# A change to a kernel

A Trainium2 kernel in raw Bass. Each change is traced through the code before it is run; then its result is given, and at the end why.

## The inputs

From the reference program:

~~~python
D_MODEL = 1024
BATCH = 1
SEQ = 256
DEPTH = 1
PLE_DIM = 256
CONV_WIDTH = D_MODEL // 2
CONV_HEADS = 8
CONV_K = 3
SGU_WIDTH = D_MODEL // 2
SGU_HEADS = 8
SGU_HEAD_DIM = SGU_WIDTH // SGU_HEADS
CHUNK = 128
MIX_WIDTH = CONV_WIDTH + SGU_WIDTH
IN_PROJ_WIDTH = 3 * CONV_WIDTH + 2 * SGU_WIDTH
N_GROUPS = 4
EXPERTS_PER_GROUP = 8
TOP_K_INNER = 2
D_EXPERT = D_MODEL // 2
EPS = 1e-6
CHUNK_2 = 64
CONV_DIM = D_MODEL // 2
CONV_WIDTH_2 = 31
N_HEADS = 8
HEAD_DIM = 64
ATT_DIM = N_HEADS * HEAD_DIM
QBLOCK = 128
D_FF = ((8 * D_MODEL + 3 * 256 - 1) // (3 * 256)) * 256
IN_COLS = 2 * CONV_DIM + 3 * ATT_DIM + 2 * D_MODEL
_drawn_inputs = setup_inputs
def setup_inputs(seed=0):
    out = dict(first_inputs(seed))
    for name, value in second_inputs(seed + 1).items():
        if name != "x":
            out[name + "_2"] = value
    return out
def setup_inputs(seed=0):
    import zlib
    import numpy as np
    out = dict(_drawn_inputs(seed))
    spreads = {}
    factors = {'b_group': 2.791,
     'b_router': 3.754,
     'g_ple': 6.17,
     'conv_ln_b_2': 5.093,
     'b_conv_branch_2': 2.992}
    for name, (base, spread) in spreads.items():
        noise = np.random.default_rng([zlib.crc32(name.encode()), seed]).standard_normal(out[name].shape)
        drawn = base * np.exp(spread * noise) if base else spread * noise
        out[name] = __import__('jax').numpy.asarray(drawn.astype(out[name].dtype))
    for name, factor in factors.items():
        out[name] = (out[name] * factor).astype(out[name].dtype)
    return out
~~~

## The kernel

This version passes the check below. Parts that the changes do not touch are left out, as marked.

~~~python
from contextlib import ExitStack
import numpy as np
import concourse.bass as bass
from concourse import mybir
F32 = mybir.dt.float32
I32 = mybir.dt.int32
ALU = mybir.AluOpType
ACT = mybir.ActivationFunctionType
AX = mybir.AxisListType.X
T = 256
D = 1024
NE = 32
CAP = 64
NP = NE // 2
EPS = 1e-6
RING = 8
SLOT = 4096
C_ID, C_U, C_TRI, C_NM, C_IOTA, C_IX = 0, 128, 256, 384, 768, 832
N_CST = 840
VEC = {}
_at = 0
for _n, _w in (("g_mix", 8), ("w_conv", 12), ("g_sgu", 4), ("g_ffn", 8), ("g_ple", 8), ("g_final", 8),
# ... lines 23 to 26 left out
N_VEC = _at
def moe_order():
    return [(k, 2 * q + r) for q in range(NP) for k in "gud" for r in range(2)]
def stream():
    out = [("in1", i) for i in range(5)] + [("out1", i) for i in range(2)] + [("pproj", 0)]
    out += moe_order()
    out += [("pgate", i) for i in range(2)] + [("in2", i) for i in range(9)]
    out += [("cb", 0), ("ab", 0)] + [("out2", i) for i in range(2)]
    out += [("fup", i) for i in range(11)] + [("fdn", i) for i in range(6)]
    return out
def build(nc, dr, out_ap):
    ctx = ExitStack()
    with ctx:
        def sem(name):
            return ctx.enter_context(nc.semaphore(name))
        ring = ctx.enter_context(nc.sbuf_tensor("ring", [128, RING, SLOT], F32))
        cst = ctx.enter_context(nc.sbuf_tensor("cst", [128, N_CST], F32))
        vec = ctx.enter_context(nc.sbuf_tensor("vec", [128, N_VEC], F32))
        wr = ctx.enter_context(nc.sbuf_tensor("wr", [128, 8, 36], F32))
        ones = ctx.enter_context(nc.sbuf_tensor("ones", [128, 3, 128], F32))
        flag = ctx.enter_context(nc.sbuf_tensor("flag", [128, 1], I32))
        eps = ctx.enter_context(nc.sbuf_tensor("eps", [128, 1], F32))
        NAR = 18688
        arena = ctx.enter_context(nc.sbuf_tensor("arena", [128, NAR], F32))
        ps = [ctx.enter_context(nc.psum_tensor(f"ps{i}", [128, 512], F32)) for i in range(8)]
        def A(at, *shape):
            n = 1
            for s in shape:
                n *= s
            assert at + n <= NAR, (at, n)
            v = arena[:, at:at + n]
            if len(shape) == 2:
                v = v.rearrange("p (a b) -> p a b", a=shape[0])
            elif len(shape) == 3:
                v = v.rearrange("p (a b c) -> p a b c", a=shape[0], b=shape[1])
            return v
        names = ("pe", "dve", "act", "pool", "sp")
        queue = {n: [] for n in names}
        done_sem = {n: sem("done_" + n) for n in names}
        count = {n: 0 for n in names}
        seen = {n: {} for n in names}
        def wait(eng, toks):
            for tok in toks:
                s, v = tok
                if seen[eng].get(id(s), 0) < v:
                    seen[eng][id(s)] = v
                    queue[eng].append(lambda e, s=s, v=v: e.wait_ge(s, v))
        def op(eng, fn, *toks):
            wait(eng, toks)
            count[eng] += 1
            s = done_sem[eng]
            queue[eng].append(lambda e: fn(e).then_inc(s, 1))
            return (s, count[eng])
        def last(eng):
            return (done_sem[eng], count[eng])
        def all_last():
            return [last(n) for n in ("pe", "dve", "act") if count[n]]
        def load(eng, dst, src, s, *toks):
            wait(eng, toks)
            queue[eng].append(lambda e: e.dma_start(dst, src).then_inc(s, 16))
            return (s, 16)
        def mms(lst, *toks):
            wait("pe", toks)
            for o, l, r, a, z in lst[:-1]:
                queue["pe"].append(lambda e, o=o, l=l, r=r, a=a, z=z: e.matmul(
                    o, l, r, start=a, stop=z, skip_group_check=True))
            o, l, r, a, z = lst[-1]
            return op("pe", lambda e: e.matmul(o, l, r, start=a, stop=z, skip_group_check=True))
        def tts(lst, ident, *toks):
            wait("pe", toks)
            for o, i in lst[:-1]:
                queue["pe"].append(lambda e, o=o, i=i: e.transpose(o, i, ident))
            o, i = lst[-1]
            return op("pe", lambda e: e.transpose(o, i, ident))
        bank_free = [[] for _ in range(8)]
        def tt(o, a, b, f, *toks, eng="dve"):
            return op(eng, lambda e: e.tensor_tensor(o, a, b, f), *toks)
        def ts(o, a, s1, s2, f0, f1, *toks, eng="dve"):
            if f1 is None:
                return op(eng, lambda e: e.tensor_scalar(o, a, s1, s2, f0), *toks)
            return op(eng, lambda e: e.tensor_scalar(o, a, s1, s2, f0, f1), *toks)
        def stt(o, a, s, b, f0, f1, *toks):
            return op("dve", lambda e: e.scalar_tensor_tensor(out=o, in0=a, scalar=s, in1=b, op0=f0, op1=f1), *toks)
        def act(o, a, f, *toks, **kw):
            return op("act", lambda e: e.activation(o, a, f, **kw), *toks)
        def red(o, a, f, *toks):
            return op("dve", lambda e: e.tensor_reduce(o, a, AX, f), *toks)
        M, ADD, SUB, MAX = ALU.mult, ALU.add, ALU.subtract, ALU.max
        order = stream()
        index = {k: i for i, k in enumerate(order)}
        ring_sem = [sem(f"ring{i}") for i in range(RING)]
        freed = {}
        def slot(key):
            i = index[key]
            return ring[:, i % RING, :], (ring_sem[i % RING], 16 * (i // RING + 1))
        def free(key, tok):
            freed[index[key]] = tok
        ident = cst[:, C_ID:C_ID + 128]
        U = cst[:, C_U:C_U + 128]
        tri = cst[:, C_TRI:C_TRI + 128]
        nm = cst[:, C_NM:C_NM + 384]
        iota = cst[:, C_IOTA:C_IOTA + CAP]
        ix8 = cst[:, C_IX:C_IX + 8]
        one, inv1024, inv512 = ones[:, 0, :], ones[:, 1, :], ones[:, 2, :]
        def vcol(name, i):
            return vec[:, VEC[name] + i:VEC[name] + i + 1]
        XT = A(0, 8, 256)
        XK = A(2048, 2, 1024)
        H1 = A(4096, 8, 256)
        MIX = A(6144, 8, 256)
        PP = A(8192, 8, 256)
        SQ = A(10240, 8, 256)
        o = 12288
        VG = A(o, 2, 512)
        UG = A(o + 1024, 4, 256)
        Z = A(o + 2048, 4, 258)
        CR = A(o + 3080, 4, 256)
        PT = A(o + 4104, 2, 256)
        R1B = A(o + 4616, 256)
        BB = A(o + 4872, 4, 128)
        SM = A(o + 5384, 720)
        WS = PP
        t_xT = load("act", XT, dr["xT"], sem("l_xT"))
        t_vec = load("act", vec[:], dr["vec"], sem("l_vec"))
        t_xk = load("act", XK, dr["x"], sem("l_xk"))
        t_cst = load("act", cst[:], dr["cst"], sem("l_cst"))
        t_wr = load("act", wr[:], dr["wr"], sem("l_wr"))
        t_ws = load("act", WS[:, 0:4, :].rearrange("p a b -> p (a b)"), dr["wsT"], sem("l_ws"))
        s_bb = sem("l_bb")
        load("act", BB[0:64], dr["b_sp"][0:1, :, :].partition_broadcast(64), s_bb)
        load("act", BB[64:128], dr["b_sp"][1:2, :, :].partition_broadcast(64), s_bb)
        t_bb = (s_bb, 32)
        t_pT = load("act", PT, dr["pT"], sem("l_pT"))
        LB = SM[:, 0:36]
        t_lb = load("act", LB, dr["lbias"].partition_broadcast(128), sem("l_lb"))
        t_eps = op("dve", lambda e: e.memset(eps[:], EPS))
        op("dve", lambda e: e.memset(ones[:, 0, :], 1.0))
        op("dve", lambda e: e.memset(ones[:, 1, :], 1.0 / 1024))
        t_ones = op("dve", lambda e: e.memset(ones[:, 2, :], 1.0 / 512))
        t_zpad = op("dve", lambda e: e.memset(Z[:, :, 0:2], 0.0))
        def scale_cols(dst, src, name, *toks):
            return [ts(dst[:, c, :], src[:, c, :], vcol(name, c), None, M, None, *toks) for c in range(8)]
        def squares(dst, src, toks):
            return [act(dst[:, c, :], src[:, c, :], ACT.Square, toks[c]) for c in range(len(toks))]
        def mean_pe(bank, at, src, w, toks):
            n = len(toks)
            wait("pe", bank_free[bank])
            for c in range(n):
                tok = mms([(ps[bank][:, at:at + 256], w, src[:, c, :], c == 0, c == n - 1)], toks[c])
            return tok
        def rsqrt(dst, src, *toks):
            a = act(dst, src, ACT.Sqrt, t_eps, *toks, bias=eps[:, 0:1])
            return op("dve", lambda e: e.reciprocal(dst, dst), a)
        XG = SQ
        t_xg = scale_cols(XG, XT, "g_mix", t_xT, t_vec)
        SQ0 = MIX
        t_sq = squares(SQ0, XT, [t_xT] * 8)
        RT = SM[:, 40:42]
# ... lines 185 to 191 left out
        for i in range(2):
# ... lines 193 to 195 left out
            if i == 0:
                wait("pe", [t_ones])
                t_m = mean_pe(2, 0, SQ0, inv1024, t_sq)
        free(("in1", 0), t_v[1])
# ... lines 200 to 202 left out
        VS = SM[:, 42:44]
        VM = SM[:, 44:46]
        t_g = []
        for i in range(2):
            t_g.append(act(VG[:, i, :], ps[i][:, :], ACT.Gelu_apprx_tanh, t_v[i], t_rt, scale=RT[:, i:i + 1],
                           accum_out=VS[:, i:i + 1]))
            bank_free[i] = [t_g[i]]
        t = ts(VM, VS, -1.0 / 512, None, M, None, t_g[1])
        t_xc = [ts(VG[:, i, :], VG[:, i, :], VM[:, i:i + 1], None, ADD, None, t, t_g[i]) for i in range(2)]
        VV = SM[:, 46:48]
        for i in range(2):
            t = act(SM[:, 200:712], VG[:, i, :], ACT.Square, t_xc[i], last("act"), accum_out=VV[:, i:i + 1])
        t = ts(VV, VV, 1.0 / 512, None, M, None, t)
        t = rsqrt(VV, VV, t)
        t_vn = [ts(VG[:, i, :], VG[:, i, :], VV[:, i:i + 1], None, M, None, t) for i in range(2)]
        def project(key, n_out, src, t_src, evac, banks, c_n=8, at=0):
            w, t_w = slot(key)
            w = w.rearrange("p (c n) -> p c n", c=c_n)
            for j in range(n_out):
                b = banks[j % len(banks)]
                wait("pe", bank_free[b])
                for c in range(c_n):
                    tok = mms([(ps[b][:, 0:256], w[:, c, at + j * 128:at + j * 128 + 128], src[:, c, :],
                                c == 0, c == c_n - 1)], t_w, t_src[c])
                bank_free[b] = evac(j, ps[b][:, 0:256], tok)
            return tok
        t_u = []
        def ev_u(j, p, tok):
            t_u.append(act(UG[:, j, :], p, ACT.Gelu_apprx_tanh, tok))
            return [t_u[-1]]
        free(("in1", 1), project(("in1", 1), 4, H1, t_h1, ev_u, [3, 4, 5, 6]))
        t_c = []
        def ev_c(j, p, tok):
            t_c.append(act(CR[:, j, :], p, ACT.Copy, tok))
            return [t_c[-1]]
        free(("in1", 2), project(("in1", 2), 4, H1, t_h1, ev_c, [0, 1, 2, 7]))
        t_cv = []
        def ev_x(j, p, tok):
            z = Z[:, j, 2:258]
            a = tt(z, p, CR[:, j, :], M, tok, t_c[j], t_zpad)
            k = ts(CR[:, j, :], z, vcol("w_conv", 8 + j), None, M, None, a)
            k = stt(CR[:, j, :], Z[:, j, 1:257], vcol("w_conv", 4 + j), CR[:, j, :], M, ADD, k)
            t_cv.append(stt(CR[:, j, :], Z[:, j, 0:256], vcol("w_conv", j), CR[:, j, :], M, ADD, k))
            return [a]
        free(("in1", 3), project(("in1", 3), 4, H1, t_h1, ev_x, [3, 4, 5, 6]))
        t_mix = []
        def ev_b(j, p, tok):
            t_mix.append(tt(MIX[:, j, :], p, CR[:, j, :], M, tok, t_cv[j], t_m))
            return [t_mix[-1]]
        free(("in1", 4), project(("in1", 4), 4, H1, t_h1, ev_b, [0, 1, 2, 7]))
        wsv = WS[:, 0:4, :].rearrange("p a (h t) -> p (a h) t", h=2)
        t_msk = op("pool", lambda e: e.affine_select(
            out=wsv, in_=wsv, compare_op=ALU.is_ge, fill=0.0, base=0, pattern=[[0, 8], [1, 128]],
            channel_multiplier=-1), t_ws)
        t_s = []
        for j in range(4):
            b = 3 + j
            wait("pe", bank_free[b] + [t_msk] + t_vn)
            lst = []
            for hh in range(2):
# ... lines 263 to 267 left out
            mx = MIX[:, 4 + j, :].rearrange("p (i t) -> p i t", i=2)
            k = None
            for i in range(2):
                k = stt(mx[:, i, :], ps[b][:, i * 128:i * 128 + 128], vcol("g_sgu", j), BB[:, j, :], M, ADD, tok, t_bb,
# ... lines 272 to 275 left out
        for n in range(2):
            w, t_w = slot(("out1", n))
            w = w.rearrange("p (c n) -> p c n", c=8)
            for i in range(2):
                b = [0, 1, 2, 7][2 * n + i]
                wait("pe", bank_free[b])
                for c in range(8):
                    tok = mms([(ps[b][:, :], MIX[:, c, i * 128:i * 128 + 128], w[:, c, :], c == 0, c == 7)],
# ... lines 284 to 290 left out
        for i in range(2):
            t = act(SQ[:, 0:4, :].rearrange("p a b -> p (a b)"), XK[:, i, :], ACT.Square, t_x1a, last("act"), last("pe"),
                    scale=1.0 / 32, accum_out=R2[:, i:i + 1])
        t_r2 = rsqrt(R2, R2, t)
        t_wrg = None
        for c in range(8):
            t_wrg = ts(wr[:, c, :], wr[:, c, :], vcol("g_ffn", c), None, M, None, t_wr)
        t_xT1 = []
        for q in range(4):
            b = 3 + q
            tok = tts([(ps[b][:, (cc * 2 + i) * 128:(cc * 2 + i) * 128 + 128],
                        XK[:, i, (2 * q + cc) * 128:(2 * q + cc) * 128 + 128]) for cc in range(2) for i in range(2)],
                      ident, t_x1a, t_cst, *bank_free[b])
            dst = XT[:, 2 * q:2 * q + 2, :].rearrange("p a b -> p (a b)")
            if q % 2:
                k = act(dst, ps[b][:, :], ACT.Copy, tok)
            else:
                k = op("dve", lambda e, dst=dst, b=b: e.tensor_copy(dst, ps[b][:, :]), tok)
            bank_free[b] = [k]
            t_xT1 += [k, k]
        wait("pe", [t_wrg] + bank_free[0] + bank_free[1])
        for i in range(2):
            for c in range(8):
# ... lines 314 to 322 left out
        for j in range(8):
            b = [2, 7, 3, 4][j % 4]
            tok = mms([(ps[b][:, 0:256], w[:, c, j * 128:j * 128 + 128], PT[:, c, :], c == 0, c == 1)
                       for c in range(2)], t_w, t_pT, *bank_free[b])
            k = act(PP[:, j, :], ps[b][:, 0:256], ACT.Copy, tok, last("pe"))
            bank_free[b] = [k]
            t_pp.append(k)
        free(("pproj", 0), tok)
        q = [50]
        def small(n):
            v = SM[:, q[0]:q[0] + n]
            q[0] += n
            assert q[0] <= 720
            return v
        LG = small(72).rearrange("p (i n) -> p i n", i=2)
# ... lines 338 to 340 left out
        GL = LG[:, :, 0:4]
        EL = LG[:, :, 4:36].rearrange("p i (g e) -> p i g e", g=4)
        def first_max(src, n, t):
            mx = small(2)
            eq = small(2 * n).rearrange("p (i n) -> p i n", i=2)
            mn = small(2)
            t = red(mx, src, ALU.max, t)
            tm = t
            t = tt(eq, src, mx.unsqueeze(2).to_broadcast([128, 2, n]), ALU.is_equal, t)
            t = tt(eq, eq, ix8[:, 0:n].unsqueeze(1).to_broadcast([128, 2, n]), M, t, t_cst)
            t = red(mn, eq, ALU.min, t)
            t = tt(eq, ix8[:, 0:n].unsqueeze(1).to_broadcast([128, 2, n]), mn.unsqueeze(2).to_broadcast([128, 2, n]),
                   ALU.is_equal, t)
            return mx, eq, tm, t
        gm, goh, tm, t_goh = first_max(GL, 4, t)
        ngm = small(2)
        t = ts(ngm, gm, -1.0, None, M, None, tm)
        gex = small(8).rearrange("p (i n) -> p i n", i=2)
        gs = small(2)
        for i in range(2):
            t_gs = act(gex[:, i, :], GL[:, i, :], ACT.Exp, t, bias=ngm[:, i:i + 1], accum_out=gs[:, i:i + 1])
        em = small(64).rearrange("p (i g e) -> p i g e", i=2, g=4)
        t = None
        for i in range(2):
            t = tt(em[:, i], EL[:, i], goh[:, i, :].unsqueeze(2).to_broadcast([128, 4, 8]), M, t_goh)
        es = small(16).rearrange("p (i e) -> p i e", i=2)
        for i in range(2):
            tr = red(es[:, i, :], em[:, i].rearrange("p g e -> p e g"), ALU.add, t)
        v1, oh1, _, t1 = first_max(es, 8, tr)
        e2 = small(16).rearrange("p (i e) -> p i e", i=2)
        t = stt(e2, oh1, -1e30, es, M, ADD, t1)
        v2, oh2, _, t2 = first_max(e2, 8, t)
        dv = small(2)
        t = tt(dv, v2, v1, SUB, t2)
        ex = small(2)
        t_ex = act(ex, dv, ACT.Exp, t)
        den = small(2)
        t = ts(den, ex, 1.0, None, ADD, None, t_ex)
        t = tt(den, den, gs, M, t, t_gs)
        w1 = small(2)
        t = op("dve", lambda e: e.reciprocal(w1, den), t)
        w2 = small(2)
        t = tt(w2, w1, ex, M, t)
        inn = small(16).rearrange("p (i e) -> p i e", i=2)
        inb = small(16).rearrange("p (i e) -> p i e", i=2)
        for i in range(2):
            k = ts(inn[:, i, :], oh1[:, i, :], w1[:, i:i + 1], None, M, None, t)
        for i in range(2):
            t = stt(inn[:, i, :], oh2[:, i, :], w2[:, i:i + 1], inn[:, i, :], M, ADD, k)
        k = tt(inb, oh1, oh2, ADD, t2)
        comb = small(64).rearrange("p (i g e) -> p i g e", i=2, g=4)
        mask = small(64).rearrange("p (i g e) -> p i g e", i=2, g=4)
        for i in range(2):
            gb = goh[:, i, :].unsqueeze(2).to_broadcast([128, 4, 8])
            t_mk = tt(mask[:, i], inb[:, i, :].unsqueeze(1).to_broadcast([128, 4, 8]), gb, M, k)
            t_cb = tt(comb[:, i], inn[:, i, :].unsqueeze(1).to_broadcast([128, 4, 8]), gb, M, t)
        mk = mask.rearrange("p i g e -> p i (g e)")
        cb = comb.rearrange("p i g e -> p i (g e)")
        wait("pe", bank_free[0] + bank_free[1] + [t_mk])
        t_pos = mms([(ps[0][:, 0:32], U, mk[:, 0, :], True, True),
                     (ps[0][:, 32:64], U, mk[:, 1, :], True, False),
                     (ps[0][:, 32:64], one, mk[:, 0, :], False, True),
                     (ps[0][:, 64:96], one, mk[:, 0, :], True, False),
                     (ps[0][:, 64:96], one, mk[:, 1, :], False, True)])
        pos = small(64).rearrange("p (i e) -> p i e", i=2)
        t = stt(pos, ps[0][:, 0:64].rearrange("p (i e) -> p i e", i=2), 1.0, mk, ADD, M, t_pos)
        t_ps = ts(pos, pos, -1.0, None, ADD, None, t)
        cm = small(1)
        t = red(cm, ps[0][:, 64:96], ALU.max, t_pos)
        bank_free[0] = [t]
        t_flag = ts(flag[:], cm, float(CAP), None, ALU.is_gt, None, t)
        o = 12288
        YS = A(2048, 1024)
        SB = [A(o + 256 * k, 2, 2, CAP) for k in range(2)]
        SC = A(o + 512, 2, 2, CAP)
        SCT = [A(o + 768 + 256 * k, 256) for k in range(2)]
        SG = A(o + 1280, 512)
        HD = A(o + 1792, 512)
        HT = A(o + 2304, 4, 128)
        HC = [A(6144 + 1024 * k, 8, 2 * CAP) for k in range(2)]
        assert o + 2816 <= o + 4104
        fence = all_last()
        for n in ("dve", "act", "pe"):
            wait(n, fence)
        t_hc, t_sct, t_gat, t_gu, t_scat, t_ys, t_htr, t_dn, t_ht = ({} for _ in range(9))
        t_ctr = {}
        def after(d, k):
            return [d[k]] if k in d else []
        def gather(q):
            k = q % 2
            e0 = 2 * q
            for i in range(2):
                io = iota.unsqueeze(1).to_broadcast([128, 2, CAP])
                pb = pos[:, i, e0:e0 + 2].unsqueeze(2).to_broadcast([128, 2, CAP])
                t = tt(SB[k][:, i], io, pb, ALU.is_equal, t_ps, *after(t_gat, q - 2))
            for i in range(2):
                c2 = cb[:, i, e0:e0 + 2].unsqueeze(2).to_broadcast([128, 2, CAP])
                tc = tt(SC[:, i], SB[k][:, i], c2, M, t, t_cb, *after(t_ctr, q - 1))
            for z in range(2):
                bk = 2 + z
                lst = []
                for c in range(4):
                    for i in range(2):
                        lst.append((ps[bk][:, c * 128:c * 128 + 128],
                                    x1h[:, i, (4 * z + c) * 128:(4 * z + c) * 128 + 128],
                                    SB[k][:, i].rearrange("p e s -> p (e s)"), i == 0, i == 1))
                tok = mms(lst, t, *t_x1h, *bank_free[bk])
                g = vec[:, VEC["g_ffn"] + 4 * z:VEC["g_ffn"] + 4 * z + 4].unsqueeze(2).to_broadcast([128, 4, 128])
                t_hc[q] = tt(HC[k][:, 4 * z:4 * z + 4, :], ps[bk][:, :].rearrange("p (c s) -> p c s", c=4), g,
                             M, tok, *after(t_gu, q - 2))
                bank_free[bk] = [t_hc[q]]
            t_gat[q] = tok
            t_ctr[q] = tts([(ps[4][:, i * 128:i * 128 + 128], SC[:, i].rearrange("p e s -> p (e s)"))
                            for i in range(2)], ident, tc, *bank_free[4])
            t_sct[q] = act(SCT[k], ps[4][:, 0:256], ACT.Copy, t_ctr[q], *after(t_scat, q - 2))
            bank_free[4] = [t_sct[q]]
        def gate_up(q):
            hc = HC[q % 2]
            for bk, key in ((0, "g"), (1, "u")):
                ws = [slot((key, 2 * q + r)) for r in range(2)]
                wv = [w_.rearrange("p (c n) -> p c n", c=8) for w_, _ in ws]
                lst = [(ps[bk][64 * r:64 * r + 64, :], hc[:, c, 64 * r:64 * r + 64], wv[r][:, c, :], c == 0, c == 7)
                       for c in range(8) for r in range(2)]
                tok = mms(lst, ws[0][1], ws[1][1], t_hc[q], *bank_free[bk])
                free((key, 2 * q), tok)
                free((key, 2 * q + 1), tok)
                if key == "g":
                    s = act(SG, ps[0][:, :], ACT.Silu, tok, *after(t_h, q - 1))
                    bank_free[0] = [s]
            t_gu[q] = tok
            t_h[q] = tt(HD, ps[1][:, :], SG, M, s, tok, *after(t_htr, q - 1))
            bank_free[1] = [t_h[q]]
        t_h = {}
        def down(q):
            t_htr[q] = tts([(ps[4][:, f * 128:f * 128 + 128], HD[:, f * 128:f * 128 + 128]) for f in range(4)], ident,
                           t_h[q], *bank_free[4])
            t_ht[q] = act(HT.rearrange("p a b -> p (a b)"), ps[4][:, :], ACT.Copy, t_htr[q], *after(t_dn, q - 1))
            bank_free[4] = [t_ht[q]]
            ws = [slot(("d", 2 * q + r)) for r in range(2)]
            wv = [w_.rearrange("p (c n) -> p c n", c=4) for w_, _ in ws]
            t_ys[q] = []
            for n in range(2):
                bk = 5 + n
                lst = [(ps[bk][64 * r:64 * r + 64, :], HT[:, f, 64 * r:64 * r + 64],
                        wv[r][:, f, n * 512:n * 512 + 512], f == 0, f == 3) for f in range(4) for r in range(2)]
                tok = mms(lst, ws[0][1], ws[1][1], t_ht[q], *bank_free[bk])
                k = act(YS[:, n * 512:n * 512 + 512], ps[bk][:, :], ACT.Copy, tok, *after(t_scat, q - 1))
                bank_free[bk] = [k]
                t_ys[q].append(k)
            free(("d", 2 * q), tok)
            free(("d", 2 * q + 1), tok)
            t_dn[q] = tok
        t_acc = {j: t_xT1[2 * j] for j in range(4)}
        def scatter(q):
            for z in range(4):
                bk = [7, 5, 6, 7][z]
                tok = mms([(ps[bk][:, y * 256:y * 256 + 256], YS[:, (2 * z + y) * 128:(2 * z + y) * 128 + 128],
                            SCT[q % 2], True, True) for y in range(2)], t_ys[q][z // 2], t_sct[q], *bank_free[bk])
                x = XT[:, 2 * z:2 * z + 2, :].rearrange("p a b -> p (a b)")
                t_acc[z] = tt(x, x, ps[bk][:, :], ADD, tok, t_acc[z])
                bank_free[bk] = [t_acc[z]]
            t_scat[q] = tok
        gather(0)
        for q in range(NP):
            gate_up(q)
            if q:
                scatter(q - 1)
            if q + 1 < NP:
                gather(q + 1)
            down(q)
        scatter(NP - 1)
        fence = all_last()
        HO = A(10240, 8, 256)
        WG = [A(2048 + 1024 * k, 8, 128) for k in range(2)]
        OH = A(6144, 4, 256)
        WD = A(6144 + 1024, 4, 128)
        OS = A(6144 + 1536, 256)
        CO = A(o, 2, 32)
        COT = A(o + 64, 256)
        s_over = {n: sem("over_" + n) for n in ("pe", "dve", "act", "dma")}
        over = {n: [] for n in names}
        ocnt = {n: 0 for n in s_over}
        def oop(eng, fn, *toks):
            for s, v in toks:
                over[eng].append(lambda e, s=s, v=v: e.wait_ge(s, v))
            ocnt[eng] += 1
            over[eng].append(lambda e: fn(e).then_inc(s_over[eng], 1))
            return (s_over[eng], ocnt[eng])
        def oload(dst, src, *toks):
            for s, v in toks:
                over["pool"].append(lambda e, s=s, v=v: e.wait_ge(s, v))
            ocnt["dma"] += 16
            over["pool"].append(lambda e: e.dma_start(dst, src).then_inc(s_over["dma"], 16))
            return (s_over["dma"], ocnt["dma"])
        def omm(lst, *toks):
            for s, v in toks:
                over["pe"].append(lambda e, s=s, v=v: e.wait_ge(s, v))
            for o_, l, r, a, z in lst[:-1]:
                over["pe"].append(lambda e, o_=o_, l=l, r=r, a=a, z=z: e.matmul(
                    o_, l, r, start=a, stop=z, skip_group_check=True))
            o_, l, r, a, z = lst[-1]
            return oop("pe", lambda e: e.matmul(o_, l, r, start=a, stop=z, skip_group_check=True))
        t = None
        for c in range(8):
            for i in range(2):
                tp = oop("pe", lambda e, c=c, i=i: e.transpose(
                    ps[0][:, i * 128:i * 128 + 128], x1h[:, i, c * 128:c * 128 + 128], ident), *([t] if t else []))
            t = oop("dve", lambda e, c=c: e.tensor_scalar(HO[:, c, :], ps[0][:, 0:256], vcol("g_ffn", c), None, M), tp)
        k = oop("dve", lambda e: e.tensor_scalar(CO, pos, float(CAP) - 0.5, None, ALU.is_ge))
        k = oop("dve", lambda e: e.tensor_tensor(CO, CO, cb, M), k)
        for i in range(2):
            tp = oop("pe", lambda e, i=i: e.transpose(ps[0][0:32, i * 128:i * 128 + 128], CO[:, i, :], ident), k, t)
        t_ready = oop("dve", lambda e: e.tensor_copy(COT[0:32, :], ps[0][0:32, 0:256]), tp)
        t_od = t_ready
        t_wfree = t_dfree = None
        for x in range(NE):
            tb = omm([(ps[1][:, 0:256], ident[0:32, x:x + 1].to_broadcast([32, 128]), COT[0:32, :], True, True)],
                     t_od, t_ready)
            for j in range(4):
                tl = None
                for z, key in enumerate(("g", "u")):
                    src = dr["moe"][index[(key, x)] - 8].rearrange("p (c n) -> p c n", c=8)[:, :, j * 128:j * 128 + 128]
                    tl = oload(WG[z], src, *([t_wfree] if t_wfree else []))
                for z in range(2):
                    tp = omm([(ps[2 + z][:, 0:256], WG[z][:, c, :], HO[:, c, :], c == 0, c == 7) for c in range(8)],
                             tl, t_od, tb)
                t_wfree = tp
                ta = oop("act", lambda e: e.activation(OS, ps[2][:, 0:256], ACT.Silu), tp, t_od)
                t_od = oop("dve", lambda e: e.tensor_tensor(OS, OS, ps[3][:, 0:256], M), ta)
                t_od = oop("dve", lambda e, j=j: e.tensor_tensor(OH[:, j, :], OS, ps[1][:, 0:256], M), t_od)
            t_hd = t_od
            for j in range(8):
                src = dr["moe"][index[("d", x)] - 8].rearrange("p (f n) -> p f n", f=4)[:, :, j * 128:j * 128 + 128]
                tl = oload(WD, src, *([t_dfree] if t_dfree else []))
                tp = omm([(ps[4][:, 0:256], WD[:, f, :], OH[:, f, :], f == 0, f == 3) for f in range(4)], tl, t_od)
                t_dfree = tp
                t_od = oop("dve", lambda e, j=j: e.tensor_tensor(XT[:, j, :], XT[:, j, :], ps[4][:, 0:256], ADD), tp)
        def guard(eng):
            wait(eng, fence + [t_flag])
            def emit(e, eng=eng):
                v = e.value_load(flag[0:1, 0:1], min_val=0, max_val=1)
                with e.If(v > 0):
                    for f in over[eng]:
                        f(e)
                    e.wait_ge(*t_od)
            queue[eng].append(emit)
        t_moe = [t_acc[q] for q in range(4)]
        for eng in ("pe", "dve", "act", "pool"):
            guard(eng)
        XG = A(4096, 8, 256)
        SQ = A(6144, 8, 256)
        RB = A(o + 512, 4, 256)
        XN = A(2048, 8, 256)
        TM = A(o + 1536, 4, 256)
        t_xg = scale_cols(XG, XT, "g_ple", *t_moe)
        t_sq = squares(SQ, XT, [t_moe[c // 2] for c in range(8)])
        w, t_w = slot(("pgate", 0))
        t_p = []
        t_xn, t_g3, t_sq1, t_sq2 = [], [], [], []
        XN2 = A(8192, 8, 256)
        banks = [0, 1, 2, 3, 4, 5, 6]
        def ple_out(j):
            b, tok = t_p[j]
            k = j % 4
            a = tt(TM[:, k, :], ps[b][:, 0:256], RB[:, 0, :], M, tok, t_r3, *([t_xn[j - 4]] if j >= 4 else []))
            bank_free[b] = [a]
            a = act(TM[:, k, :], TM[:, k, :], ACT.Sigmoid, a)
            a = tt(TM[:, k, :], TM[:, k, :], PP[:, j, :], M, a, t_pp[j])
            a = tt(XT[:, j, :], XT[:, j, :], TM[:, k, :], ADD, a)
            t_xn.append(a)
            g = ts(XN[:, j, :], XT[:, j, :], vcol("g_final", j), None, M, None, a)
            t_g3.append(g)
            t_sq1.append(act(SQ[:, j, :], XT[:, j, :], ACT.Square, a, t_m))
            t_sq2.append(act(XN2[:, j, :], XN[:, j, :], ACT.Square, g))
        for j in range(8):
            if j == 1:
                t_m = mean_pe(7, 0, SQ, inv1024, t_sq)
                t_r3 = rsqrt(RB[:, 0, :], ps[7][:, 0:256], t_m)
                bank_free[7] = [t_r3]
            w, t_w = slot(("pgate", j // 4))
            w = w.rearrange("p (c n) -> p c n", c=8)
            b = banks[j % 7]
            wait("pe", bank_free[b])
            for c in range(8):
                tok = mms([(ps[b][:, 0:256], w[:, c, (j % 4) * 128:(j % 4) * 128 + 128], XG[:, c, :], c == 0, c == 7)],
# ... lines 626 to 644 left out
        SGC = A(2048, 8, 256)
        SGA = A(4096, 8, 256)
        CU = A(10240, 4, 286)
        CA = A(8192, 4, 256)
        QT = A(8192 + 1024, 4, 256)
        KT = A(o + 2560, 4, 256)
        VT = A(o + 3584, 2, 512)
        ZM = A(11384, 2, 384)
        o2 = o + 4608
        AB = A(o2, 2, 384)
        AT = A(o2 + 768, 4, 256)
        assert 11384 + 768 <= o
        GS = KT
        t_gs = []
        def ev_gs(j, p, tok):
            t_gs.append(act(GS[:, j, :], p, ACT.Sigmoid, tok))
            return [t_gs[-1]]
        free(("in2", 0), project(("in2", 0), 4, H5, t_h5, ev_gs, [0, 1, 2, 3]))
        t_cpad = op("dve", lambda e: e.memset(CU[:, :, 0:30], 0.0))
        t_glu = []
        def ev_glu(j, p, tok):
            t_glu.append(tt(CU[:, j, 30:286], p, GS[:, j, :], M, tok, t_gs[j]))
            return [t_glu[-1]]
# ... lines 668 to 670 left out
        def tap(j, k):
            src = CU[:, j, k:k + 256]
            wv = vec[:, VEC["dw_w"] + 4 * k + j:VEC["dw_w"] + 4 * k + j + 1]
            if k == 0:
                t_tap[j] = ts(CA[:, j, :], src, wv, vcol("dw_b", j), M, ADD, t_glu[j], t_cpad, t_m2)
            else:
                t_tap[j] = stt(CA[:, j, :], src, wv, CA[:, j, :], M, ADD, t_tap[j])
        for k in range(31):
            for j in range(4):
                taps.append((j, k))
        def some_taps(n):
            for _ in range(min(n, len(taps))):
                tap(*taps.pop(0))
        t_q, t_k, t_vv = [], [], []
        def ev_q(j, p, tok):
            t_q.append(act(QT[:, j, :], p, ACT.Copy, tok, t_m2))
            return [t_q[-1]]
        def ev_k(j, p, tok):
            t_k.append(act(KT[:, j, :], p, ACT.Copy, tok, t_glu[3]))
            return [t_k[-1]]
# ... lines 691 to 704 left out
        def scores(h):
# ... lines 706 to 711 left out
            k = h % 2
            old = [t_c2[h - 2]] if h >= 2 else []
            t_zm[h] = stt(ZM[:, k, :], ps[b][:, 0:384], 0.125, nm, M, ADD, tok, *old)
            bank_free[b] = [t_zm[h]]
            old = [t_av[h - 2]] if h >= 2 else []
            x = AB[:, k, :]
            a = act(x, ZM[:, k, :], ACT.Abs, t_zm[h], *old)
# ... lines 719 to 721 left out
        def suffix(h, t_p):
            b = 4 + h % 2
            k = h % 2
            x = AB[:, k, :]
            tok = mms([(ps[b][:, 0:256], tri, x[:, 0:256], True, False),
                       (ps[b][:, 128:256], one, x[:, 256:384], False, True),
                       (ps[b][:, 256:384], tri, x[:, 256:384], True, True)], t_p, *bank_free[b])
            a = tt(x, ZM[:, k, :], ps[b][:, 0:384], SUB, tok)
            t_c2[h] = a
            bank_free[b] = [a]
            return act(x, x, ACT.Exp, a)
        t_attT = [None] * 4
        def values(h, t_a):
            b = 6 + (h // 2) % 2
            r = 64 * (h % 2)
            x = AB[:, h % 2, :]
            tok = mms([(ps[b][r:r + 64, 0:256], VT[:, 0, h * 64:h * 64 + 64], x[:, 0:256], True, False),
                       (ps[b][r:r + 64, 128:256], VT[:, 1, h * 64:h * 64 + 64], x[:, 256:384], False, True)],
                      t_a, *t_vv, *(bank_free[b] if h % 2 == 0 else []))
            t_av[h] = tok
            if h % 2:
                j = h // 2
                t_attT[j] = act(AT[:, j, :], ps[b][:, 0:256], ACT.Copy, tok)
                bank_free[b] = [t_attT[j]]
# ... lines 746 to 748 left out
        def gates(n, half):
            key = G0[n]
            w, t_w = slot(key)
            w = w.rearrange("p (c n) -> p c n", c=8)
            dst = SGC if n < 2 else SGA
            for j in (2 * half, 2 * half + 1):
                b = j % 2
                tok = mms([(ps[b][:, 0:256], w[:, c, j * 128:j * 128 + 128], H5[:, c, :], c == 0, c == 7)
                           for c in range(8)], t_w, *bank_free[b])
                jj = 4 * (n % 2) + j
                t_sg[n // 2, jj] = act(dst[:, jj, :], ps[b][:, 0:256], ACT.Sigmoid, tok, t_x4[7], t_h5[7])
                bank_free[b] = [t_sg[n // 2, jj]]
            if half:
                free(key, tok)
        for s in range(10):
            if s < 8:
# ... lines 765 to 774 left out
        TMP = A(6144, 4, 256)
        MU = A(6144 + 1024, 256)
        RS = A(6144 + 1280, 256)
# ... lines 778 to 782 left out
        wait("act", fence)
        wait("dve", fence)
        t_s = [act(TMP[:, j, :], CA[:, j, :], ACT.Square, t_xc[j]) for j in range(4)]
        t_m = mean_pe(1, 0, TMP, inv512, t_s)
# ... lines 787 to 792 left out
        MG = A(10240, 8, 256)
# ... lines 794 to 815 left out
        MX = A(2048, 8, 256)
        SQ = A(4096, 8, 256)
# ... lines 818 to 821 left out
            def ev(j, p, tok, n=n):
                jj = 4 * n + j
                t_sq.append(act(SQ[:, jj, :], p, ACT.Square, tok))
                t_mx.append(act(MX[:, jj, :], p, ACT.Copy, tok, t_vec, scale=vcol("post2", jj)))
                return [t_mx[-1]]
# ... lines 827 to 832 left out
        XG = A(6144, 8, 256)
# ... lines 834 to 841 left out
        FF = A(8192, 22, 256)
        TG = A(13824, 4, 256)
        R7 = A(14848, 256)
        GB = A(15104, 1024)
        SM2 = A(16128, 8)
        fence = all_last()
        wait("act", fence)
        t_gb = load("act", GB, dr["gpost"].partition_broadcast(128), sem("l_gb"))
        fb = [0, 1, 2, 3, 4, 5, 6]
        ix = [0]
        t_ff = []
        t_r7 = None
        t_tg = {}
        for s in range(11):
            w, t_w = slot(("fup", s))
            w = w.rearrange("p (c n) -> p c n", c=8)
            src, t_src = (XG, t_xg) if s == 0 else (H7, t_h7)
            pend = []
            for j in range(2):
                bs = []
                for z in range(2):
                    b = fb[ix[0] % 7]
                    ix[0] += 1
                    wait("pe", bank_free[b])
                    for c in range(8):
                        at = z * 256 + j * 128
# ... lines 868 to 877 left out
            for jj, ((b0, k0), (b1, k1)) in pend:
                g = TG[:, jj % 2, :]
                u = TG[:, 2 + jj % 2, :]
                old = [t_ff[jj - 2]] if jj >= 2 else []
                if s == 0:
                    a = tt(g, ps[b0][:, 0:256], R7, M, k0, t_r7, *old)
# ... lines 884 to 887 left out
                    t_ff.append(tt(FF[:, jj, :], g, u, M, a, bb, *fence))
                else:
                    a = act(g, ps[b0][:, 0:256], ACT.Silu, k0, *old)
                    bank_free[b0] = [a]
                    t_ff.append(tt(FF[:, jj, :], ps[b1][:, 0:256], g, M, a, k1))
                    bank_free[b1] = [t_ff[-1]]
            if s == 4:
                X5 = A(4096, 2, 1024)
                t_x5k = []
                for i in range(2):
                    for q in range(2):
# ... lines 899 to 904 left out
                        t_x5k.append(k)
        s_out = sem("s_out")
        OUT = XG
        OUT = A(6144, 2, 1024)
        SCR = A(2048, 2, 1024)
        t_lastup = tok
        for i in range(2):
            ss = SM2[:, 2 * i:2 * i + 2]
            t = []
            for n in range(2):
                wait("pe", bank_free[2 * i + n])
            for k in range(22):
                w, t_w = slot(("fdn", k // 4))
# ... lines 918 to 937 left out
        for i, (name, n) in enumerate(order):
            src = dr["moe"][i - 8] if name in "gud" else dr[src_of[name]][n]
            if (name, n) == ("fdn", 5):
                src = src[:, 0:2048]
            dst = ring[:, i % RING, 0:src.shape[1]]
            wait("sp", [freed[i - RING]] if i >= RING else [])
            queue["sp"].append(lambda e, dst=dst, src=src, i=i: e.dma_start(dst, src).then_inc(ring_sem[i % RING], 16))
        block = ctx.enter_context(nc.Block())
        @block.tensor
        def _(e):
            for f in queue["pe"]:
                f(e)
        @block.vector
        def _(e):
            for f in queue["dve"]:
                f(e)
        @block.scalar
        def _(e):
            for f in queue["act"]:
                f(e)
        @block.gpsimd
        def _(e):
            for f in queue["pool"]:
                f(e)
        @block.sync
        def _(e):
            for f in queue["sp"]:
                f(e)
def _cols(a, n):
    k = a.shape[0]
    w = a.shape[1] // n
    return np.ascontiguousarray(a.reshape(k // 128, 128, n, w).transpose(2, 1, 0, 3)).reshape(n, 128, -1)
def _feat(v):
    return v.reshape(-1, 128).T
def _layout(i):
    r = {}
    x = i["x"][0]
    r["x"] = np.ascontiguousarray(x.reshape(2, 128, 1024).transpose(1, 0, 2))
    r["xT"] = np.ascontiguousarray(x.T.reshape(8, 128, 256).transpose(1, 0, 2))
    r["pT"] = np.ascontiguousarray(i["p"][0, 0].T.reshape(2, 128, 256).transpose(1, 0, 2))
    w = i["w_in"][0]
    r["w_in"] = _cols(np.concatenate([w[:, 2048:], w[:, 1536:2048], w[:, 512:1024], w[:, 1024:1536], w[:, :512]], 1), 5)
    r["w_out"] = _cols(i["w_out"][0], 2)
    pp = i["w_ple_proj"][0]
    r["w_pp"] = _cols(pp, 1)
    r["w_pg"] = _cols(i["w_ple_gate"][0], 2)
    g, u, d = (i[k][0].reshape((NE,) + i[k].shape[3:]) for k in ("w_gate", "w_up", "w_down"))
    src = {"g": g, "u": u, "d": d}
    moe = np.empty((96, 128, SLOT), g.dtype)
    for n, (k, e) in enumerate(moe_order()):
        moe[n] = _cols(src[k][e], 1)[0]
    r["moe"] = moe
    w = i["w_in_2"]
    r["w_in2"] = _cols(np.concatenate([w[:, 512:1024], w[:, 0:512], w[:, 1024:]], 1), 9)
    r["w_cb"] = _cols(i["w_conv_branch_2"], 1)
    r["w_ab"] = _cols(i["w_att_branch_2"], 1)
    r["w_out2"] = _cols(i["w_out_2"], 2)
    w = i["w_ffn_up_2"].reshape(1024, 2, 11, 256).transpose(0, 2, 1, 3).reshape(1024, 5632)
    r["w_up2"] = _cols(w, 11)
    dn = i["w_ffn_down_2"]
    dn = np.concatenate([dn, dn[:256]], 0)
    r["w_dn2"] = np.ascontiguousarray(dn.reshape(6, 4, 128, 1024).transpose(0, 2, 1, 3)).reshape(6, 128, SLOT)
    wr = np.concatenate([i["w_group"][0], i["w_router"][0].transpose(1, 0, 2).reshape(1024, 32)], 1)
    r["wr"] = np.ascontiguousarray(wr.reshape(8, 128, 36).transpose(1, 0, 2))
    r["lbias"] = np.concatenate([i["b_group"][0], i["b_router"][0].reshape(-1)])[None]
    r["wsT"] = np.ascontiguousarray(i["w_spatial"][0].transpose(2, 0, 1)).reshape(128, 1024)
    r["b_sp"] = np.ascontiguousarray(i["b_spatial"][0].reshape(4, 2, 128).transpose(1, 0, 2))
    r["gpost"] = i["norm_ffn_post_2"][None]
    v = [_feat(i["g_mix"][0]), i["w_conv"][0].reshape(12, 128).T, _feat(i["g_sgu"][0]), _feat(i["g_ffn"][0]),
         _feat(i["g_ple"][0]), _feat(i["g_final"]), _feat(i["norm_mix_pre_2"]),
         i["conv_dw_w_2"].reshape(124, 128).T, _feat(i["conv_dw_b_2"]), _feat(i["conv_ln_g_2"]),
         _feat(i["conv_ln_b_2"]), _feat(i["b_conv_branch_2"]), _feat(i["norm_mix_post_2"]),
         _feat(i["norm_ffn_pre_2"])]
    r["vec"] = np.ascontiguousarray(np.concatenate(v, 1))
    c = np.zeros((128, N_CST), np.float32)
    k = np.arange(128)
    c[:, C_ID:C_ID + 128] = np.eye(128)
    c[:, C_U:C_U + 128] = k[:, None] < k[None]
    c[:, C_TRI:C_TRI + 128] = k[:, None] >= k[None]
    nmd = np.where(k[:, None] < k[None], 0.0, -1e30)
    c[:, C_NM:C_NM + 128] = nmd
    c[:, C_NM + 256:C_NM + 384] = nmd
    c[:, C_IOTA:C_IOTA + CAP] = np.arange(CAP)
    c[:, C_IX:C_IX + 8] = np.arange(8) - 64.0
    r["cst"] = c
    return r
def kernel(**inputs):
    import concourse.bacc as bacc
    from concourse.bass_utils import run_bass_kernel_spmd
    nc = bacc.Bacc("TRN2", target_bir_lowering=False, num_devices=1)
    arrays, dr = {}, {}
    for name, a in _layout({k: np.asarray(v) for k, v in inputs.items()}).items():
        a = np.ascontiguousarray(a)
        arrays["in_" + name] = a
        dr[name] = nc.dram_tensor("in_" + name, a.shape, mybir.dt.from_np(a.dtype), kind="ExternalInput").ap()
    out = nc.dram_tensor("out_0", (1, T, D), F32, kind="ExternalOutput").ap()
    build(nc, dr, out)
    r = run_bass_kernel_spmd(nc, [arrays], core_ids=[0])
    return r.results[0]["out_0"]
~~~

## The check

Each version is built for the chip and then run in the instruction-level simulator with its race detector on. The run must end, and the outputs must be finite and agree with the reference within bounds. A version can fail by a data race, a semaphore race, a deadlock, NaN or inf, wrong values, a read of memory that it has not written, or a refusal by the build. The simulator fills memory that was never written with NaN and refuses most reads of bytes that still belong to an earlier tile. The race detector takes semaphore waits and drains, with what follows from them, as order. Queue order serves between TensorE's matmuls and transposes, except in the row-tile case below; on another engine it does not order a compute instruction's write after an earlier compute instruction's read, whatever the distance. It also counts as data races, when nothing orders them, two engines on one PSUM bank and 32-partition quadrant, reads included; two matmuls from different row tiles of one tiling mode into one bank and quadrant; and two Pool instructions in which different Q7 cores both read or both write the same 16 partitions, the cores being counted from each operand's start partition. A wait on an engine's compute instruction covers its earlier compute instructions. Most reads of SBUF or PSUM bytes last written under another tensor's name are refused, padding included.

## Change 1, to the kernel above

~~~diff
--- before.py
+++ after.py
@@ -408,7 +408,7 @@
         cm = small(1)
         t = red(cm, ps[0][:, 64:96], ALU.max, t_pos)
         bank_free[0] = [t]
-        t_flag = ts(flag[:], cm, float(CAP), None, ALU.is_gt, None, t)
+        t_flag = ts(flag[:], cm, 8.0, None, ALU.is_gt, None, t)
         o = 12288
         YS = A(2048, 1024)
         SB = [A(o + 256 * k, 2, 2, CAP) for k in range(2)]
@@ -517,7 +517,7 @@
         OS = A(6144 + 1536, 256)
         CO = A(o, 2, 32)
         COT = A(o + 64, 256)
-        s_over = {n: sem("over_" + n) for n in ("pe", "dve", "act", "dma")}
+        s_over = {n: sem("over_" + n) for n in ("pe", "dve", "act", "g", "u", "d")}
         over = {n: [] for n in names}
         ocnt = {n: 0 for n in s_over}
         def oop(eng, fn, *toks):
@@ -526,12 +526,12 @@
             ocnt[eng] += 1
             over[eng].append(lambda e: fn(e).then_inc(s_over[eng], 1))
             return (s_over[eng], ocnt[eng])
-        def oload(dst, src, *toks):
+        def oload(which, dst, src, *toks):
             for s, v in toks:
                 over["pool"].append(lambda e, s=s, v=v: e.wait_ge(s, v))
-            ocnt["dma"] += 16
-            over["pool"].append(lambda e: e.dma_start(dst, src).then_inc(s_over["dma"], 16))
-            return (s_over["dma"], ocnt["dma"])
+            ocnt[which] += 16
+            over["pool"].append(lambda e: e.dma_start(dst, src).then_inc(s_over[which], 16))
+            return (s_over[which], ocnt[which])
         def omm(lst, *toks):
             for s, v in toks:
                 over["pe"].append(lambda e, s=s, v=v: e.wait_ge(s, v))
@@ -546,7 +546,7 @@
                 tp = oop("pe", lambda e, c=c, i=i: e.transpose(
                     ps[0][:, i * 128:i * 128 + 128], x1h[:, i, c * 128:c * 128 + 128], ident), *([t] if t else []))
             t = oop("dve", lambda e, c=c: e.tensor_scalar(HO[:, c, :], ps[0][:, 0:256], vcol("g_ffn", c), None, M), tp)
-        k = oop("dve", lambda e: e.tensor_scalar(CO, pos, float(CAP) - 0.5, None, ALU.is_ge))
+        k = oop("dve", lambda e: e.tensor_scalar(CO, pos, 8.0 - 0.5, None, ALU.is_ge))
         k = oop("dve", lambda e: e.tensor_tensor(CO, CO, cb, M), k)
         for i in range(2):
             tp = oop("pe", lambda e, i=i: e.transpose(ps[0][0:32, i * 128:i * 128 + 128], CO[:, i, :], ident), k, t)
@@ -557,13 +557,13 @@
             tb = omm([(ps[1][:, 0:256], ident[0:32, x:x + 1].to_broadcast([32, 128]), COT[0:32, :], True, True)],
                      t_od, t_ready)
             for j in range(4):
-                tl = None
+                tl = []
                 for z, key in enumerate(("g", "u")):
                     src = dr["moe"][index[(key, x)] - 8].rearrange("p (c n) -> p c n", c=8)[:, :, j * 128:j * 128 + 128]
-                    tl = oload(WG[z], src, *([t_wfree] if t_wfree else []))
+                    tl.append(oload(key, WG[z], src, *([t_wfree] if t_wfree else [])))
                 for z in range(2):
                     tp = omm([(ps[2 + z][:, 0:256], WG[z][:, c, :], HO[:, c, :], c == 0, c == 7) for c in range(8)],
-                             tl, t_od, tb)
+                             tl[z], t_od, tb)
                 t_wfree = tp
                 ta = oop("act", lambda e: e.activation(OS, ps[2][:, 0:256], ACT.Silu), tp, t_od)
                 t_od = oop("dve", lambda e: e.tensor_tensor(OS, OS, ps[3][:, 0:256], M), ta)
@@ -571,7 +571,7 @@
             t_hd = t_od
             for j in range(8):
                 src = dr["moe"][index[("d", x)] - 8].rearrange("p (f n) -> p f n", f=4)[:, :, j * 128:j * 128 + 128]
-                tl = oload(WD, src, *([t_dfree] if t_dfree else []))
+                tl = oload("d", WD, src, *([t_dfree] if t_dfree else []))
                 tp = omm([(ps[4][:, 0:256], WD[:, f, :], OH[:, f, :], f == 0, f == 3) for f in range(4)], tl, t_od)
                 t_dfree = tp
                 t_od = oop("dve", lambda e, j=j: e.tensor_tensor(XT[:, j, :], XT[:, j, :], ps[4][:, 0:256], ADD), tp)
@@ -1017,7 +1017,7 @@
     nmd = np.where(k[:, None] < k[None], 0.0, -1e30)
     c[:, C_NM:C_NM + 128] = nmd
     c[:, C_NM + 256:C_NM + 384] = nmd
-    c[:, C_IOTA:C_IOTA + CAP] = np.arange(CAP)
+    c[:, C_IOTA:C_IOTA + CAP] = np.where(np.arange(CAP)<8,np.arange(CAP),-7.)
     c[:, C_IX:C_IX + 8] = np.arange(8) - 64.0
     r["cst"] = c
     return r
~~~

### Trace

1. The hunks, in order.
 - `t_flag`: threshold `float(CAP)` becomes 8.0; touches `flag`, `cm`.
 - `s_over`: one "dma" semaphore becomes three, "g", "u", "d".
 - `oload`: a `which` argument selects semaphore and counter.
 - `CO`: threshold 63.5 becomes 7.5.
 - gate/up loop: `tl` becomes a list, and matmul z waits on `tl[z]`; touches WG[0], WG[1], ps[2], ps[3].
 - down loop: `oload("d", WD, ...)`; touches WD, ps[4].
 - `_layout`: iota columns 8 to 63 become -7.

2. Threshold arithmetic. `t_pos` puts the strict prefix count in ps[0]; then `stt(pos, ..., 1.0, mk, ADD, M)` and `-1.0` give the 0-based position for a chosen token and -1 otherwise. Iota is now 0..7, then -7. Could -7 match an unchosen token's -1? No, they differ, so the columns for slots 8 to 63 in `SB` are all zero. The bulk path carries positions 0..7. `CO` keeps positions ≥ 7.5, hence 8 and up. Each pair is handled once. `cm > 8` holds exactly when some position is 8 or more, so the branch is taken whenever it is needed. There are 512 assignments over 32 experts, a mean of 16, so some count exceeds 8 on any input. The overflow code certainly runs.

3. Do zero slots upset the bulk path? HC columns of 0 give gate 0 and up 0, Silu(0)*0 = 0, YS row 0, SCT row 0. Everything is finite. The printed code uses `iota` only in `gather`. The `C_IX` columns begin at 832, after 768+64, and are unaffected.

4. Entry to the branch. `guard` waits `fence + [t_flag]` on pe, dve, act and pool; `fence` holds the last pe, dve and act tokens after `scatter(15)`. So YS, HC, SB and all banks are quiet before WG (2048..4095), OH (6144..7167), WD (7168..7679), OS (7680..7935), HO (10240..12287), CO (12288..12351) and COT (12352..12607) are written. `pos` and `cb` lie in SM from 17672. PP (8192..10239) is not touched. The flag is 1 and fits `max_val=1`. Where `x1h` lies is in omitted lines; that it avoids HO cannot be read here.

5. HO build. At c=0 two transposes fill ps[0] columns 0..255, and dve waits on the second, which covers the first. At c=1 the transposes wait on `t`, the dve read. c=7 is the same. CO: the multiply waits `k`; the two CO transposes wait `k, t`, so ps[0] is free; `t_ready` waits `tp`. COT rows 0..31 are written, and only those are read.

6. Broadcast matmul: stationary `ident[0:32, x:x+1].to_broadcast([32,128])`, moving COT[0:32], K=32, out ps[1][:,0:256]. Could it clash with K=128 matmuls as another row tile in one bank? Inside the branch ps[1] receives only this matmul, and earlier use is behind the fence. Overwriting at x=1 waits `t_od`, the last XT add, which dve issues after its last OH read of ps[1] and which covers it. This holds.

7. Load semaphores, x=0, j=0. Pool issues g to WG[0] (g=16) and u to WG[1] (u=16). PE waits g≥16 for z=0 and u≥16 for z=1. At j=1 both loads wait `t_wfree`, the z=1 matmul, which completes after PE passed both waits and read both buffers. So g goes 16→32 only after its earlier value was consumed; u likewise. Middle trip x=16, j=0: targets g=u=16*65=1040, the previous 1024 already consumed. Last: 2048. Can another increment meet a g wait? Each semaphore has a single DMA in flight. The Trainium skill's DMA page warns that two in-flight DMAs sharing a semaphore can satisfy a wait early; the split removes that sharing.

8. "d": j=0 targets 16. The load for j=1 waits `t_dfree`, the matmul that waited d≥16 and read WD. The last target is 16*256=4096. Across experts `t_dfree` persists, so WD at x=1, j=0 still waits for the x=0, j=7 matmul. No overlap.

9. Bank reuse in the gate/up loop. PE writes ps[2] and ps[3] at j=1 after `t_od` of j=0. That is the OH multiply, which followed the ps[3] read, which followed `ta`, the act read of ps[2]. ACT waits `tp` of z=1, covering z=0 by TensorE order, and `t_od` frees OS. The first dve multiply has one PSUM input (ps[3]) and the second one (ps[1]); both instructions are legal. Its view of ps[3] and ps[1] goes through `ta`, then `tp`.

10. OH reuse at x=1, j=0: dve has already waited the `tp` of x=0, j=7's down matmul, so PE's reads of OH are over. ps[4] at j+1 waits the XT add that read it. XT[:, j] at x=1 is read and written by dve with PE waits in between that required the former add: ordered. The reads of HO wait `t_od`, which follows `t_ready`.

11. Values. WG is `[128, c, 128]` of a 512-wide gate or up weight, contracted with HO over c, giving hidden rows j*128..; the coefficient varies along the token axis, as ps[1] does. The down product gives feature rows j by tokens, the layout of XT. CO column x is the flat (g e) index, matching `moe_order`'s expert number, and `index[...] - 8` subtracts 5+2+1 earlier entries. Is the factor applied twice? Once, in OH. Sums match the bulk formula.

12. Late-bound names. The lambdas run in the Block, at the end of the build. `dst`, `src`, `which` are locals of `oload`; `c`, `i`, `j` are defaults where used. CO, COT, OS, OH, HO, pos, cb are not rebound in the printed lines. `t_od` in `emit` resolves to the final token, dve value 8+3+32*16 = 523, which every guarded engine awaits.

13. Exit. After that wait, act writes SQ (6144..), dve writes XG (4096..) and later XN (2048..). The final XT add follows all PE, ACT and DMA work in the branch, by the chains above. The sp queue touches only the ring. Do two more semaphores matter? The printed `sem` calls stay far under 256.

14. Weighing. No hazard stays open in the printed code. The riskiest new access is the pool load into WG on its own semaphore while the previous one is consumed; `*([t_wfree] if t_wfree else [])` together with `tl[z]` closes it. The remaining doubts are the unseen `x1h` placement and the first real execution of the branch. The forecast is a pass, with the result split between eight slots and the dense overflow path.

Verdict before the run: it passes the check (chance of passing: 85 in 100).

### Result

The version passed the check.

## Why change 1 passed

A near version failed with a semaphore race:

~~~text
SemaphoreRace: PE (I-1973) waits for semaphore $125 over_dma >= 128, which can be met by Pool (I-10857) (incremented it to 112), Pool (I-10859) (incremented it to 128) and also by Pool (I-10859) (incremented it to 128), Pool (I-10860) (incremented it to 144): on hardware the wait may pass after either.
~~~

From that version to this one:

~~~diff
--- before.py
+++ after.py
@@ -518,5 +518,5 @@
         CO = A(o, 2, 32)
         COT = A(o + 64, 256)
-        s_over = {n: sem("over_" + n) for n in ("pe", "dve", "act", "dma")}
+        s_over = {n: sem("over_" + n) for n in ("pe", "dve", "act", "g", "u", "d")}
         over = {n: [] for n in names}
         ocnt = {n: 0 for n in s_over}
@@ -527,10 +527,10 @@
             over[eng].append(lambda e: fn(e).then_inc(s_over[eng], 1))
             return (s_over[eng], ocnt[eng])
-        def oload(dst, src, *toks):
+        def oload(which, dst, src, *toks):
             for s, v in toks:
                 over["pool"].append(lambda e, s=s, v=v: e.wait_ge(s, v))
-            ocnt["dma"] += 16
-            over["pool"].append(lambda e: e.dma_start(dst, src).then_inc(s_over["dma"], 16))
-            return (s_over["dma"], ocnt["dma"])
+            ocnt[which] += 16
+            over["pool"].append(lambda e: e.dma_start(dst, src).then_inc(s_over[which], 16))
+            return (s_over[which], ocnt[which])
         def omm(lst, *toks):
             for s, v in toks:
@@ -558,11 +558,11 @@
                      t_od, t_ready)
             for j in range(4):
-                tl = None
+                tl = []
                 for z, key in enumerate(("g", "u")):
                     src = dr["moe"][index[(key, x)] - 8].rearrange("p (c n) -> p c n", c=8)[:, :, j * 128:j * 128 + 128]
-                    tl = oload(WG[z], src, *([t_wfree] if t_wfree else []))
+                    tl.append(oload(key, WG[z], src, *([t_wfree] if t_wfree else [])))
                 for z in range(2):
                     tp = omm([(ps[2 + z][:, 0:256], WG[z][:, c, :], HO[:, c, :], c == 0, c == 7) for c in range(8)],
-                             tl, t_od, tb)
+                             tl[z], t_od, tb)
                 t_wfree = tp
                 ta = oop("act", lambda e: e.activation(OS, ps[2][:, 0:256], ACT.Silu), tp, t_od)
@@ -572,5 +572,5 @@
             for j in range(8):
                 src = dr["moe"][index[("d", x)] - 8].rearrange("p (f n) -> p f n", f=4)[:, :, j * 128:j * 128 + 128]
-                tl = oload(WD, src, *([t_dfree] if t_dfree else []))
+                tl = oload("d", WD, src, *([t_dfree] if t_dfree else []))
                 tp = omm([(ps[4][:, 0:256], WD[:, f, :], OH[:, f, :], f == 0, f == 3) for f in range(4)], tl, t_od)
                 t_dfree = tp
~~~

The weakest place is the step from an expert's gate/up loads to its first `WD` load. For x=0 Pool issues `WG[0]` and `WG[1]` at j=3, then `WD` at once: `*([t_dfree] if t_dfree else [])` is empty, and for later experts that token is already met. So the `WD` load can be in flight beside the last two `WG` loads.

In the near version all three raised `over_dma`. Its loads count 16 each, so the j=3 pair ends at 112 and 128 and the first `WD` load at 144, as the message says. PE's wait for 128 could be filled by the `WG[1]` and `WD` loads while `WG[0]` was still landing.

Here `.then_inc(s_over[which], 16)` and `tl[z]` give each buffer its own semaphore. `t_wfree` and `t_dfree` hold the next load on each until PE has passed the previous wait, so only one increment can meet each wait. The advice is in the Trainium skill's DMA page: one semaphore per in-flight slot; it matters where a wait needs only some of the loads in flight, as the message shows for PE's wait for 128.

The kernel before the change has the shared semaphore too. Its guard `cm > 64` likely kept the branch from being entered (no printed run shows it). With 512 assignments over 32 experts, `cm > 8` is certain.

On a chip. No chip run of this version is shown, and a pass in the simulator leaves that open.

The trace in hindsight. The forecast was right. Step 7 decided it: "Each semaphore has a single DMA in flight", with targets that recount to 1040 and 2048; step 8 does the same for "d", ending at 4096. Neither spells out that the first `WD` load of an expert may overlap the j=3 `WG` loads, which is the overlap the near version's message names. The dve total of 523 and the arena ranges in step 4 also recount. Step 4 left the placement of `x1h` to unprinted lines. The pass settles that placement for the simulator, along with the execution of the overflow branch, the broadcast matmul with 32 contraction rows and the split of positions at 8.

To carry over. When a change makes a rarely taken branch run, list for each DMA semaphore every load that may be in flight together, including the first load of the next loop with its empty or already met wait. Where a wait needs only some of them, check that each buffer has its own semaphore and that its reload waits for the consumer.
